# A change to a kernel

A Trainium2 kernel in raw Bass. Each change is traced through the code before it is run; then its result is given, and at the end why.

## The inputs

From the reference program:

~~~python
D_MODEL = 1024
BATCH = 1
SEQ = 256
DEPTH = 1
DEC_BATCH = 8
DEC_SEQ = 1
PAST_LEN = 2048
PAGE_SIZE = 128
N_META = 16
RET_HEADS = 4
RET_DK = 128
RET_DV = 256
RET_QK = RET_HEADS * RET_DK
RET_V = RET_HEADS * RET_DV
CHUNK = 128
LEAD_PAD = (-N_META) % CHUNK
ROPE_BASE = 10000.0
POOL_WINDOWS = (2, 4, 8, 16)
POOL_GROUPS = 4
POOL_GROUP_DIM = D_MODEL // 8
POOL_WIDTH = POOL_GROUPS * POOL_GROUP_DIM
POOL_BUF = max(POOL_WINDOWS) - 1
N_EXPERTS = 32
TOP_K = 4
D_FF = D_MODEL
SWIGLU_LIMIT = 7.0
SWIGLU_ALPHA = 1.702
MOE_BLOCK = 128
EPS = 1e-6
IN_WIDTHS = (RET_QK, RET_QK, RET_V, RET_V, POOL_WIDTH, D_MODEL, D_MODEL)
IN_TOTAL = sum(IN_WIDTHS)
IN_SPLITS = tuple(int(s) for s in np.cumsum(IN_WIDTHS)[:-1])
kernel_name = "gated_retention_pool_moe_step"
_drawn_inputs = setup_inputs
def setup_inputs(seed: int = 0) -> dict:
    key = jax.random.key(seed)
    ks = jax.random.split(key, 24)
    f32 = jnp.float32
    nrm = lambda k, shape, s: jax.random.normal(k, shape, f32) * s
    return {
        "x_prompt": nrm(ks[0], (BATCH, SEQ, D_MODEL), 1.0),
        "x_sample": nrm(ks[1], (DEC_BATCH, DEC_SEQ, D_MODEL), 1.0),
        "state_ret": nrm(ks[2], (DEPTH, DEC_BATCH, RET_HEADS, RET_DK, RET_DV), 0.5),
        "state_pool": nrm(ks[3], (DEPTH, DEC_BATCH, POOL_BUF, POOL_WIDTH), 1.0),
        "meta_tokens": nrm(ks[4], (N_META, D_MODEL), 1.0),
        "norm_mix": 1.0 + nrm(ks[5], (DEPTH, D_MODEL), 0.05),
        "w_in": nrm(ks[6], (DEPTH, D_MODEL, IN_TOTAL), D_MODEL ** -0.5),
        "ret_gn": 1.0 + nrm(ks[7], (DEPTH, RET_V), 0.05),
        "pool_w": nrm(ks[8], (DEPTH, POOL_GROUPS, POOL_GROUP_DIM, POOL_GROUP_DIM), POOL_GROUP_DIM ** -0.5),
        "pool_scale": 1.0 + nrm(ks[9], (DEPTH, POOL_WIDTH), 0.05),
        "w_ret_branch": nrm(ks[10], (DEPTH, RET_V, D_MODEL), RET_V ** -0.5),
        "w_pool_branch": nrm(ks[11], (DEPTH, POOL_WIDTH, D_MODEL), POOL_WIDTH ** -0.5),
        "w_out": nrm(ks[12], (DEPTH, D_MODEL, D_MODEL), D_MODEL ** -0.5),
        "norm_ffn": 1.0 + nrm(ks[13], (DEPTH, D_MODEL), 0.05),
        "w_router": nrm(ks[14], (DEPTH, D_MODEL, N_EXPERTS), D_MODEL ** -0.5),
        "b_router": nrm(ks[15], (DEPTH, N_EXPERTS), 0.01),
        "w_gate_up": nrm(ks[16], (DEPTH, N_EXPERTS, D_MODEL, 2 * D_FF), D_MODEL ** -0.5),
        "b_gate_up": nrm(ks[17], (DEPTH, N_EXPERTS, 2 * D_FF), 0.02),
        "w_down": nrm(ks[18], (DEPTH, N_EXPERTS, D_FF, D_MODEL), D_FF ** -0.5),
        "b_down": nrm(ks[19], (DEPTH, N_EXPERTS, D_MODEL), 0.02),
        "norm_final": 1.0 + nrm(ks[20], (D_MODEL,), 0.05),
    }
def setup_inputs(seed=0):
    import zlib
    import numpy as np
    out = dict(_drawn_inputs(seed))
    spreads = {}
    factors = {'b_gate_up': 5.648, 'b_down': 6.54}
    for name, (base, spread) in spreads.items():
        noise = np.random.default_rng([zlib.crc32(name.encode()), seed]).standard_normal(out[name].shape)
        drawn = base * np.exp(spread * noise) if base else spread * noise
        out[name] = __import__('jax').numpy.asarray(drawn.astype(out[name].dtype))
    for name, factor in factors.items():
        out[name] = (out[name] * factor).astype(out[name].dtype)
    return out
~~~

## The kernel

This version passes the check below. Parts that the changes do not touch are left out, as marked.

~~~python
from contextlib import ExitStack
import numpy as np
import concourse.bass as bass
from concourse import mybir
F32 = mybir.dt.float32
F32R = mybir.dt.float32r
I32 = mybir.dt.int32
U32 = mybir.dt.uint32
ALU = mybir.AluOpType
ACT = mybir.ActivationFunctionType
AX = mybir.AxisListType
P = 128
D = 1024
KD = D // P
WARM = 6
NPR, NS, NM = 256, 8, 16
NT = NPR + NS
NA = NT + NM
H, DK, DV = 4, 128, 256
PG = 4
WINDOWS = (2, 4, 8, 16)
PBUF = 15
NE = 32
# ... lines 24 to 31 left out
UNIT = 2048
SLOT = 2 * UNIT
RING = 8
RING_EARLY = 6
# ... lines 36 to 45 left out
V0, K0, Q0, P0, G0, GA0, GB0 = 0, 8, 12, 16, 20, 28, 36
# ... lines 47 to 76 left out
    last = 0
# ... lines 78 to 83 left out
MIX_SLOTS = 4
C_PB = N_IN // 2
# ... lines 86 to 136 left out
def build(nc, ins, outs):
    x_prompt, x_sample, state_ret, state_pool, meta = (
        ins[n] for n in ("x_prompt", "x_sample", "state_ret", "state_pool", "meta_tokens"))
    y_prompt, y_sample, ret_prompt, pool_prompt, ret_sample, pool_sample = outs
    with ExitStack() as ctx:
        def sem(name):
            return ctx.enter_context(nc.semaphore(name))
# ... lines 144 to 146 left out
        def msb(name, n):
            return sb(name, n, F32, mixer_only)
        ring = sb("ring", RING_EARLY * SLOT)
        def slot(s):
            if s < RING_EARLY:
                return ring[:, s * SLOT:(s + 1) * SLOT]
# ... lines 153 to 158 stand in the diff
            early[0] += n
            assert early[0] <= 8 * UNIT
            return ring[:, o:o + n]
        state_s = in_ring(4 * H * DV).rearrange("p (s h v) -> p s h v", s=4, h=H)
        k_only = in_ring(2 * DK).rearrange("p (s d) -> p s d", s=2)
        rope_x = in_ring(2 * NA).rearrange("p (s t) -> p s t", s=2)
        rope_y = in_ring(2 * NA).rearrange("p (s t) -> p s t", s=2)
        v_T = in_ring(2 * NA).rearrange("p (s t) -> p s t", s=2)
        hist = in_ring(PG * P)
        p_rows = in_ring(PG * P)
        q_only = in_ring(H * NS * 32).rearrange("p (h b c) -> p h b c", h=H, b=NS)
# ... lines 170 to 172 left out
        def const(name):
            o, w = CONST[name]
            return consts[:, o:o + w] if o < N_KEPT else mix_consts[:, o - N_KEPT:o - N_KEPT + w]
        ident, ones = const("ident"), const("ones")
# ... lines 177 to 179 left out
        params = sb("params", 28 + 16 * NE)
        norm_mix, gn_w, pool_scale, norm_ffn = (params[:, a:b] for a, b in ((0, 8), (8, 16), (16, 20), (20, 28)))
        b_gu = params[:, 28:28 + 16 * NE].rearrange("p (e m) -> p e m", e=NE)
        small = sb("small", 136)
        stats = small[:, 0:24].rearrange("p (h s) -> p h s", h=H)
        moments = small[:, 24:32].rearrange("p (h s) -> p h s", h=H)
        spread = small[:, 32:36]
        sumsq, rms, rstd = small[:, 40:44], small[:, 44:47], small[:, 48:51]
# ... lines 188 to 201 left out
        u_T = msb("u_T", KD * NA).rearrange("p (k t) -> p k t", k=KD)
# ... lines 203 to 205 left out
        win_all = msb("win", 2 * (NM + NPR))
        assert KD * NA + vk.shape[1] + N_CONST - N_KEPT + PG * (NM + NPR) + 2 * (NM + NPR) >= (RING - RING_EARLY) * SLOT
        x_kept = msb("x_kept", KD * NA).rearrange("p (k t) -> p k t", k=KD)
        qk = msb("qk", H * NT + H * NA)
        q_T = qk[:, 0:H * NT].rearrange("p (h t) -> p h t", h=H)
        k_T = qk[:, H * NT:].rearrange("p (h t) -> p h t", h=H)
        gate_a = qk[:, 0:KD * NT].rearrange("p (k t) -> p k t", k=KD)
        tok = vk[:, 0:3 * D].rearrange("p (t d) -> p t d", t=3)
        v_tok = vk[:, 0:2 * D].rearrange("p (t v) -> p t v", t=2)
        k_tok = vk[:, 2 * D:2 * D + 2 * H * DK].rearrange("p (t d) -> p t d", t=2)
        small_rows = vk[:, 2 * D + 2 * H * DK:]
        v_few, k_few, k_meta = small_rows[:, 0:DV], small_rows[:, DV:DV + DK], small_rows[:, DV + DK:]
        o_s = normed[:, 2, 0:DV]
# ... lines 219 to 225 stand in the diff
        ret_s = rs.rearrange("p (s h v) -> p s h v", s=2, h=H)
        sc = msb("sc", 2 * H * P)
        scores = sc.rearrange("p (c h i) -> p c h i", c=2, h=H)
        qd_all = msb("qd", 2 * H * P)
        qd = qd_all.rearrange("p (c h i) -> p c h i", c=2, h=H)
        match = qd_all[:, 0:3 * TOPK * NE].rearrange("p (t j e) -> p t j e", t=3, j=TOPK)
        pool_w = msb("pool_w", PG * P).rearrange("p (g e) -> p g e", g=PG)
# ... lines 233 to 239 stand in the diff
        late_ring = sb("late_ring", (RING - RING_EARLY) * SLOT)
        x_T = sb("x_T", KD * P).rearrange("p (k j c) -> p k j c", k=KD, j=2)
        act_T = sb("act_T", 2 * KD * CAP).rearrange("p (j k c) -> p j k c", j=2, k=KD)
        h_raw = sb("h_raw", 2 * D).rearrange("p (j f) -> p j f", j=2)
        hg, hu, hs = (sb(n, KD * CAP).rearrange("p (m c) -> p m c", m=KD) for n in ("hg", "hu", "hs"))
        out_hi, out_lo = sb("out_hi", D, F32R), sb("out_lo", D, F32R)
        one_hot, pair_hot, gated = (sb(n, 3 * P).rearrange("p (t j c) -> p t j c", t=3, j=2)
                                    for n in ("one_hot", "pair_hot", "gated"))
        w_final = sb("w_final", D)
        b_dn = sb("b_dn", D)
# ... lines 250 to 258 left out
        psum = ctx.enter_context(nc.psum_tensor("psum", [P, 8, 512], F32))
# ... lines 260 to 264 left out
        x_in = [sem(f"x_in{t}") for t in range(3)]
        ident_in, consts_in, rows_in, hist_in, misc_in, final_in = (
            sem(n) for n in ("ident_in", "consts_in", "rows_in", "hist_in", "misc_in", "final_in"))
        wmix_in = [sem(f"wmix_in{s}") for s in range(MIX_SLOTS)]
        state_in = [sem(f"state_in{s}") for s in range(4)]
# ... lines 270 to 279 stand in the diff
            sem(n) for n in ("pooled_ready", "k_only_ready", "k_meta_ready", "few_cleared"))
        outer_read, o_s_ready, ret_out = sem("outer_read"), sem("o_s_ready"), sem("ret_out")
        spread_ready, spread_rooted = sem("spread_ready"), sem("spread_rooted")
# ... lines 283 to 289 stand in the diff
                             "place_ready"))
        dve_step, act_step, pool_step = sem("dve_step"), sem("act_step"), sem("pool_step")
        used, half_done = sem("used"), sem("half_done")
        one_hot_ready, pair_hot_ready, gated_ready, gathered, x_ready = (
            sem(n) for n in ("one_hot_ready", "pair_hot_ready", "gated_ready", "gathered", "x_ready"))
        raw_ready, hidden_turned, hidden_took, silu_ready, act_ready = (
            sem(n) for n in ("raw_ready", "hidden_turned", "hidden_took", "silu_ready", "act_ready"))
        gate_biased, gate_clipped, up_clipped = sem("gate_biased"), sem("gate_clipped"), sem("up_clipped")
        down_half, out_ready, out_split, hot_ready = (sem(n) for n in ("down_half", "out_ready", "out_split", "hot_ready"))
        gates_turned, g_T_ready, g_b_ready, scattered, y_added = (
            sem(n) for n in ("gates_turned", "g_T_ready", "g_b_ready", "scattered", "y_added"))
        gated_turned = sem("gated_turned")
        y_first_ready = sem("y_first_ready")
        bias_in, last_in = sem("bias_in"), [sem(f"last_in{i}") for i in range(3)]
        later_in = [sem(f"later_in{i}") for i in range(3)]
        x_second_ready, zeros_ready = sem("x_second_ready"), sem("zeros_ready")
        y_whole, y_kept, y_returned, y_restored = (sem(n) for n in ("y_whole", "y_kept", "y_returned", "y_restored"))
        ffn_in, b_gu_in, gates_ready = (sem(n) for n in ("ffn_in", "b_gu_in", "gates_ready"))
        y_full, y_sq, y_summed, y_weighted, y_rms, y_rstd, y_ready, y_s_ready = (
            sem(n) for n in ("y_full", "y_sq", "y_summed", "y_weighted", "y_rms", "y_rstd", "y_ready", "y_s_ready"))
        class Steps:
            def __init__(self, eng, s):
                self.eng, self.s, self.n, self.base = eng, s, 0, 0
            def __call__(self, ins):
                self.n += 1
                ins.then_inc(self.s, 1)
                return ins
            def wait(self):
                self.eng.wait_ge(self.s, self.n + self.base)
# ... lines 319 to 338 left out
        def load_chunk(sp, chunks, p, c, b=0):
            j, part, k = chunks[c]
            s = chunk_slot(chunks, c, b)
            if part == "gu":
                e = 2 * (0 if chunks is HEAD else p) + j
                src = gu_w[bass.ds(e, 1), :, k, :].rearrange("a p f -> p (a f)")
                sp.dma_start(slot(s), src).then_inc(expert_in[s], 16)
                return
            e, h = 2 * (p - 1 + j) + k % 2, k // 2
            if chunks is not LAST:
                src = dn_w[bass.ds(e, 1), :, h, :].rearrange("a p f -> p (a f)")
                sp.dma_start(slot(s), src).then_inc(expert_in[s], 16)
                return
            final = c == len(LAST) - 1
            for i, n in [(i, 1) for i in range(4)] if final else ((0, 2), (2, 2)):
                for x in range(2):
                    to = chunk_slot(chunks, c - 1 + x, b)
                    src = dn_w[bass.ds(e - 1 + x, 1), :, h, i * D:(i + n) * D].rearrange("a p f -> p (a f)")
                    sp.dma_start(slot(to)[:, i * D:(i + n) * D], src).then_inc(
# ... lines 358 to 360 left out
        def _(sp):
# ... lines 362 to 365 left out
            for t in range(2):
                sp.dma_start(tok[:, t, :], x_prompt[0, t * P:(t + 1) * P, :]).then_inc(x_in[t], 16)
            sp.wait_ge(cleared, 2)
            sp.dma_start(tok[0:NS, 2, :], x_sample.rearrange("b s d -> (b s) d")).then_inc(x_in[2], 16)
            sp.dma_start(tok[NS:NS + NM, 2, :], meta).then_inc(x_in[2], 16)
            def mix_chunk(i):
                kind, c = CHUNKS[i]
                s = i % MIX_SLOTS
                if i >= MIX_SLOTS:
                    sp.wait_ge(tile_done, last_tile(i - MIX_SLOTS) + 1)
                dst = unit(8 + s)
                if kind == "in":
# ... lines 378 to 383 stand in the diff
                else:
                    src = (w_ret if kind == "ret" else w_out)[:, :, c * 256:c * 256 + 256]
                    dst = dst.rearrange("p (k n) -> p k n", k=KD)
# ... lines 387 to 395 stand in the diff
            for s in range(4):
                sp.wait_ge(state_out[s], 32)
            sp.wait_ge(stored, 16 * 3)
            for s in range(2, 4):
                load_chunk(sp, HEAD, None, s)
            for i in range(C_PB, len(CHUNKS)):
                mix_chunk(i)
            sp.wait_ge(dve_took, T_OUT - T_YB)
            for s in range(RING_EARLY, RING):
                load_chunk(sp, HEAD, None, s)
            for s in range(2):
                sp.wait_ge(tile_done, last_tile(len(CHUNKS) - MIX_SLOTS + 2 * s + 1) + 1)
                load_chunk(sp, HEAD, None, 4 + s)
            def stream(r, chunks, p, b=0):
                for c in range(len(chunks)):
                    if chunks is LAST and chunks[c][1] == "dn" and chunks[c][2] % 2 == 0:
                        continue
                    sp.wait_ge(used, chunk_number(r, chunks, p, c) - RING + 1)
# ... lines 414 to 417 left out
            sp.wait_ge(passes_ready, 1)
# ... lines 419 to 428 left out
            sp.wait_ge(y_first_ready, 1)
            sp.dma_start(y_prompt[0, 0:P, :], normed[:, 0, :]).then_inc(y_out, 16)
            sp.wait_ge(y_s_ready, 1)
            sp.dma_start(y_sample.rearrange("b s d -> (b s) d"), normed[0:NS, 2, :]).then_inc(y_out, 16)
            sp.wait_ge(y_out, 16 * 3)
            sp.wait_ge(stored, 16 * 3)
            sp.wait_ge(ret_out, 16)
            for s in range(4):
                sp.wait_ge(state_out[s], 32)
        @block.gpsimd
        def _(pool):
            step = Steps(pool, pool_step)
            nc.gpsimd.memset(small[:, 0:4], 1.0).then_inc(cleared, 1)
            nc.gpsimd.memset(y_sums, 0.0).then_inc(zeroed, 1)
            nc.gpsimd.memset(tok[:, 2, :], 0.0).then_inc(cleared, 1)
            nc.gpsimd.memset(place[:, :, :], FAR).then_inc(zeroed, 1)
            nc.gpsimd.memset(k_few[:, :], 0.0).then_inc(few_cleared, 1)
            nc.gpsimd.memset(q_only[:, :, :, :], 0.0).then_inc(few_cleared, 1)
            pool.wait_ge(wmix_in[0], 16)
# ... lines 448 to 453 stand in the diff
            pool.dma_start(w_router, ins["w_router"].rearrange("l (k p) e -> p (l k) e", p=P)).then_inc(misc_in, 16)
            pool.dma_start(b_router[:, :], ins["b_router"].broadcast_to([P, NE])).then_inc(misc_in, 16)
            pool.dma_start(ffn_pairs.rearrange("p (k i) -> p k i", i=2),
                           ins["norm_ffn"].rearrange("l (k p i) -> p (l k) i", p=P, i=2)).then_inc(ffn_in, 16)
            pool.dma_start(pool_sample[0, :, 0:PBUF - 1, :], state_pool[0, :, 1:PBUF, :]).then_inc(stored, 16)
            def only_k(b):
                if b >= 2:
                    pool.wait_ge(aux_done, AUX_AT[("outer", b - 2)] + 1)
                nc.gpsimd.tensor_scalar(k_only[:, b % 2], k_few, const("of_row")[:, b:b + 1], None,
                                        ALU.mult).then_inc(k_only_ready, 1)
            pool.wait_ge(consts_in, 32)
            pool.wait_ge(aux_took, AUX_AT[("k", 3)] + 1)
            nc.gpsimd.tensor_scalar(k_meta, k_few, const("meta_dec"), None, ALU.mult).then_inc(k_meta_ready, 1)
# ... lines 467 to 469 left out
            for g, w in enumerate(WINDOWS):
                pool.wait_ge(act_took, P0 + g + 1)
                src, lag = p_ext[:, g], 1
                for i in range(g + 1):
                    dst = win[:, i % 2]
                    step(nc.gpsimd.tensor_tensor(dst[:, 2 * lag - 1:n], src[:, 2 * lag - 1:n],
                                                 src[:, lag - 1:n - lag], ALU.add))
                    step.wait()
                    src, lag = dst, 2 * lag
# ... lines 479 to 481 left out
                step.wait()
                step(nc.gpsimd.tensor_scalar(hist_sum[:, g], hist_sum[:, g], 1.0 / w, None, ALU.mult))
                step(nc.gpsimd.tensor_tensor(pooled[:, g, 0:NPR], src[:, NM:n], p_ext[:, g, NM:n], ALU.subtract))
                step.wait()
                nc.gpsimd.tensor_tensor(pooled[:, g, NPR:NT], hist_sum[:, g], p_s[:, g],
                                        ALU.subtract).then_inc(pooled_ready, 1)
            pool.wait_ge(params_ready, 1)
            pool.wait_ge(misc_in, 3 * 16)
            nc.gpsimd.tensor_tensor(w_router, w_router, norm_ffn.rearrange("p (k e) -> p k e", e=1).broadcast_to(
                [P, KD, NE]), ALU.mult).then_inc(router_ready, 1)
# ... lines 492 to 507 left out
            pool.dma_start(pool_sample[0, :, PBUF - 1, :], p_rows[32:32 + NS, :]).then_inc(stored, 16)
# ... lines 509 to 514 left out
            pool.dma_start(b_dn[0:NE, :], ins["b_down"].rearrange("l e d -> (l e) d")).then_inc(bias_in, 16)
            pool.dma_start(w_final[:, :], ins["norm_final"].rearrange("(a d) -> a d", a=1).broadcast_to([P, D])).then_inc(
                final_in, 16)
        @block.tensor
        def _(pe):
            mm = pe.matmul
            def aux(a):
# ... lines 522 to 525 left out
                if kind == "v":
                    j = a[1]
                    pe.wait_ge(act_took, V0 + j + 1)
                    src = v_T[:, j % 2]
# ... lines 530 to 532 left out
                elif kind == "k":
                    j = a[1]
                    pe.wait_ge(roped, j + 1)
                    src = k_T[:, j]
# ... lines 537 to 549 left out
                elif kind == "s_meta":
                    pe.wait_ge(k_meta_ready, 1)
                    for h in range(H):
                        few = slice(32 * h, 32 * h + NS + NM)
# ... lines 554 to 579 left out
                elif kind == "outer":
                    b = a[1]
                    pe.wait_ge(k_only_ready, b + 1)
                    for h in range(H):
                        few = slice(32 * h, 32 * h + NS + NM)
# ... lines 585 to 612 left out
            def add_last_logits():
                d = KD - 1
                pe.wait_ge(dve_took, T_OUT + d - T_YB + 1)
                for t in (0, 2, 1):
                    c0, n = TILES[t]
                    last = mm(psum[0:n, 3, t * NE:(t + 1) * NE], y_T[:, d, c0:c0 + n], w_router[:, d], start=False,
                              stop=False)
                last.then_inc(logits_done, 1)
            def add_squares(of, final):
                for t in range(3):
                    last = mm(psum[:, 3, 3 * NE + t:3 * NE + t + 1], of[:, t * P:(t + 1) * P], ones[:, 0:1], start=False,
                              stop=final and t == 2)
                return last
            pe.wait_ge(few_cleared, 1)
# ... lines 627 to 647 stand in the diff
                o = psum[:, n % 3]
                if n < N_IN:
# ... lines 650 to 656 stand in the diff
                        pe.wait_ge(misc_in, 3 * 16)
                    g = n - T_POOL
                    pe.wait_ge(pooled_ready, g + 1)
                    mm(o[:, 0:NT], pool_w[:, g], pooled[:, g], start=True, stop=True).then_inc(tile_done, 1)
                    continue
                elif n < T_YA:
                    d = n - T_YB
                    i, cols, x, width, nk = C_PB + d // 4, (d % 4) * P, pooled, NT, PG
                    w = unit(8 + i % MIX_SLOTS).rearrange("p (k n) -> p k n", k=PG)
                    if d == 0:
                        pe.wait_ge(act_took, T_YB)
                else:
                    d = n - (T_YA if n < T_OUT else T_OUT)
                    i = (C_RET if n < T_OUT else C_OUT) + d // 2
                    cols, width, nk = (d % 2) * P, NT, KD
                    x = z_T if n < T_OUT else gate_a
                    w = unit(8 + i % MIX_SLOTS).rearrange("p (k n) -> p k n", k=KD)
                    if n == T_YA:
# ... lines 675 to 689 stand in the diff
                        add_parts((0, 1, 2, 3))
# ... lines 691 to 696 stand in the diff
                    read_state(n - 25)
            fold_parts()
            pe.wait_ge(y_squared, KD - 1)
            add_squares(squares_sum, False)
            add_last_logits()
            pe.wait_ge(y_squared, KD)
            add_squares(squares_last, True).then_inc(squares_summed, 1)
            for t, (c0, n) in enumerate(TILES):
                for d in range(KD):
                    last = pe.transpose(banks((4, 6, 0)[t], 2)[0:n, d * P:(d + 1) * P], y_T[:, d, c0:c0 + n], ident)
# ... lines 707 to 716 left out
            mm(psum[:, 2, 2 * NE:3 * NE], ones, chosen[:, 1], start=False, stop=True).then_inc(placed, 1)
# ... lines 718 to 974 left out
                finish(passes)
        @block.scalar
        def _(act_e):
            step = Steps(act_e, act_step)
# ... lines 979 to 997 stand in the diff
                if n < K0:
                    if n >= 2:
                        act_e.wait_ge(aux_done, AUX_AT[("v", n - 2)] + 1)
                    last = nc.scalar.copy(v_T[:, n % 2], ps[:, 0:NA])
                elif n < P0:
                    j = n - K0
                    if j >= 2:
                        act_e.wait_ge(roped, j - 1)
                    w = NA if n < Q0 else NT
                    nc.scalar.copy(rope_y[0:64, j % 2, 0:w], ps[64:128, 0:w])
# ... lines 1008 to 1020 left out
                elif n < N_IN:
                    if n == GB0:
                        act_e.wait_ge(aux_done, AUX_AT[("outer", NS - 1)] + 1)
# ... lines 1024 to 1028 left out
                if n in ROOT_AFTER:
# ... lines 1030 to 1032 left out
                    A(spread[:, 0:heads], moments[:, 0:heads, 1], ACT.Sqrt, bias=const("eps")[:, 0:1]).then_inc(
# ... lines 1034 to 1036 left out
            nc.scalar.copy(logit_parts[:, :], psum[:, 7, 0:NT]).then_inc(parts_took, 1)
            act_e.wait_ge(squares_summed, 1)
            A(rms, psum[:, 3, 3 * NE:3 * NE + 3], ACT.Sqrt, bias=const("eps")[:, 0:1], scale=1.0 / D).then_inc(rms_done, 1)
            act_e.wait_ge(zeroed, 6)
            act_e.wait_ge(rstd_ready, 2)
            for t, (_, n) in enumerate(TILES):
                act_e.wait_ge(y_turned, t + 1)
                A(normed[0:n, t], banks((4, 6, 0)[t], 2)[0:n], ACT.Copy, scale=rstd[0:n, t:t + 1]).then_inc(xn_ready, 1)
            def exponents():
                act_e.wait_ge(neg_ready, 1)
                for t, (_, n) in enumerate(TILES):
                    A(expd[0:n, t], logits[0:n, t], ACT.Exp, bias=neg_top[0:n, t:t + 1]).then_inc(exp_ready, 1)
                A(sumsq[0:1, 0:1], sumsq[0:1, 0:1], ACT.Silu).then_inc(out_split, 1)
            def take_hidden(r, p, j, last):
                act_e.wait_ge(half_done, NE * r + 2 * p + j + 1)
                nc.scalar.copy(h_raw[:, j, 0:512], psum[:, 2 * j]).then_inc(raw_ready, 1)
                act_e.wait_ge(used, last + 1)
                nc.scalar.copy(h_raw[:, j, 512:D], psum[:, 2 * j + 1]).then_inc(raw_ready, 1)
            def silu(r, p, j):
                act_e.wait_ge(gate_clipped, NE * r + 2 * p + j + 1)
                A(hs[:, :, :], hg[:, :, :], ACT.Silu, scale=ALPHA).then_inc(silu_ready, 1)
            def take_gates(r, p, bank, gate):
                act_e.wait_ge(gated_turned, NPAIR * r + p + 1)
                A(g_T[:, :], psum[:, bank, 0:NT], ACT.Copy, accum_out=gate).then_inc(g_T_ready, 1)
            def take_down(r, p, last, gate):
                act_e.wait_ge(down_half, NPAIR * r + p + 1)
                act_e.wait_ge(g_T_ready, NPAIR * r + p + 1)
                A(out_hi[:, 0:512], psum[:, 4], ACT.Copy, scale=gate).then_inc(out_ready, 1)
                act_e.wait_ge(used, last + 1)
                A(out_hi[:, 512:D], psum[:, 5], ACT.Copy, scale=gate).then_inc(out_ready, 1)
# ... lines 1067 to 1069 left out
            def one_pass(r, known=None):
# ... lines 1071 to 1073 left out
                nc.scalar.copy(g_b[0:NE, :], psum[0:NE, 3, 0:NT]).then_inc(g_b_ready, 1)
# ... lines 1075 to 1098 left out
            def finish(passes):
                for i, (n, t) in enumerate(Y_HALVES):
# ... lines 1101 to 1103 left out
                    A(y_squares[t][0:rows_n, c], y_tok(t)[0:rows_n, c], ACT.Square,
                      accum_out=y_sums[0:rows_n, 3 * n + t:3 * n + t + 1]).then_inc(y_sq, 1)
                act_e.wait_ge(y_summed, 1)
                A(rms, y_sum, ACT.Sqrt, bias=const("eps")[:, 0:1], scale=1.0 / D).then_inc(y_rms, 1)
                act_e.wait_ge(y_weighted, 6)
                act_e.wait_ge(y_rstd, 1)
                A(normed[:, 1], normed[:, 1], ACT.Copy, scale=rstd[:, 1:2]).then_inc(y_ready, 1)
# ... lines 1111 to 1115 left out
            with act_e.Else():
                with act_e.Fori(0, NPASS - 1) as past:
                    r = past + 1
                    with act_e.If(passes > r):
                        act_e.wait_ge(y_whole, r)
                        for t, (_, n) in enumerate(TILES):
                            nc.scalar.copy(y_rows[t][0:n], y_tok(t)[0:n]).then_inc(y_kept, 1)
# ... lines 1123 to 1125 left out
        def _(dve):
            V = nc.vector
            step = Steps(dve, dve_step)
            def aux(a):
                i = AUX_AT[a]
                dve.wait_ge(aux_done, i + 1)
                kind, bank = a[0], AUX_BANKS[a][0]
# ... lines 1133 to 1142 stand in the diff
                    V.tensor_scalar(k_tok[:, :, c], ps[:, 0:2 * P].rearrange("p (t c) -> p t c", t=2),
                                    const("k_dec")[:, j:j + 1], None, ALU.mult)
                    if j == 0:
                        dve.wait_ge(few_cleared, 1)
                    last = V.tensor_copy(k_few[32 * j:32 * j + NS + NM], ps[0:NS + NM, 2 * P:3 * P])
                elif kind == "b_gu":
                    last = V.tensor_copy(params[:, 28:28 + 512].rearrange("p (r i) -> p i r", i=4),
                                         ps.rearrange("p (i r) -> p i r", i=4))
                elif kind == "hist":
                    for g, w in enumerate(WINDOWS):
# ... lines 1153 to 1177 left out
                elif kind == "z_s":
# ... lines 1179 to 1182 left out
                    step.wait()
# ... lines 1184 to 1190 left out
            def group_norm(i, ps, heads):
                for h in range(heads):
                    step(V.bn_stats(stats[:, h], ps[:, h * DV:(h + 1) * DV]))
                step.wait()
                for h in range(heads):
                    last = V.bn_aggr(moments[:, h], stats[:, h])
                last.then_inc(spread_ready, 1)
                dve.wait_ge(spread_rooted, i + 1)
                step(V.reciprocal(spread[:, 0:heads], spread[:, 0:heads]))
                step.wait()
                for h in range(heads):
# ... lines 1202 to 1230 stand in the diff
                    dve.wait_ge(act_took, n + 1)
                    if j == 0:
                        dve.wait_ge(consts_in, 32)
                    s = DK ** -0.5 if j < H else 1.0
                    w = NA if j < H else NT
                    x, y = rope_x[:, j % 2, 0:w], rope_y[:, j % 2, 0:w]
                    step(V.scalar_tensor_tensor(x, x, s, const("cos")[:, 0:w], ALU.mult, ALU.mult))
                    step(V.scalar_tensor_tensor(y, y, s, const("sin")[:, 0:w], ALU.mult, ALU.mult))
                    step.wait()
                    if j < H:
                        V.tensor_tensor(k_T[:, j], x, y, ALU.add).then_inc(roped, 1)
                    else:
# ... lines 1243 to 1247 left out
                        V.tensor_tensor(q_T[:, h], x[:, 0:NT], y[:, 0:NT], ALU.add).then_inc(roped, 1)
                        if h == H - 1:
                            dve.wait_ge(roped, 8)
                elif T_YB <= n < T_YA:
# ... lines 1252 to 1254 left out
                    V.tensor_tensor(gate_b[:, d], psum[:, n % 3, 0:NT], gate_b[:, d], ALU.mult).then_inc(dve_took, 1)
                elif T_YA <= n:
# ... lines 1257 to 1261 left out
                    step.wait()
                    V.tensor_tensor(gate_a[:, d], gate_a[:, d], gate_b[:, d], ALU.add).then_inc(dve_took, 1)
                for a in AUX_AFTER[n]:
                    aux(a)
                if n == 33:
                    dve.wait_ge(outer_read, NS)
                    group_norm(2, psum[:, 3, 0:DV], 1).then_inc(o_s_ready, 1)
            for n in range(T_OUT, T_END):
# ... lines 1270 to 1273 left out
                V.tensor_tensor(y_T[:, d], psum[:, n % 3, 0:NT], x_kept[:, d, 0:NT], ALU.add).then_inc(dve_took, 1)
                dve.wait_ge(dve_took, n - T_YB + 1)
                if 0 < d < KD - 1:
                    step(V.tensor_tensor(squares_last[:, 0:NT], y_T[:, d], y_T[:, d], ALU.mult))
                    step.wait()
                    V.tensor_tensor(squares_sum[:, 0:NT], squares_sum[:, 0:NT], squares_last[:, 0:NT], ALU.add).then_inc(y_squared, 1)
                    dve.wait_ge(y_squared, d + 1)
                else:
                    V.tensor_tensor((squares_last if d else squares_sum)[:, 0:NT], y_T[:, d], y_T[:, d], ALU.mult).then_inc(y_squared, 1)
            dve.wait_ge(rms_done, 2)
            V.reciprocal(rstd, rms).then_inc(rstd_ready, 1)
            dve.wait_ge(rstd_ready, 2)
# ... lines 1286 to 1289 left out
            step.wait()
            for t, (_, n) in enumerate(TILES):
                step(V.max(top[0:n, t], logits[0:n, t]))
            step.wait()
            for t, (_, n) in enumerate(TILES):
                step(V.max_index(top_i[0:n, t], top[0:n, t], logits[0:n, t]))
            step.wait()
# ... lines 1297 to 1376 left out
            def bias(e, m0):
# ... lines 1378 to 1498 left out
def kernel(**inputs):
# ... lines 1500 to 1505 left out
    ins = {n[3:]: nc.dram_tensor(n, a.shape, F32, kind="ExternalInput").ap() for n, a in arrays.items()}
# ... lines 1507 to 1510 left out
~~~

## The check

Each version is built for the chip and then run in the instruction-level simulator with its race detector on. The run must end, and the outputs must be finite and agree with the reference within bounds. A version can fail by a data race, a semaphore race, a deadlock, NaN or inf, wrong values, a read of memory that it has not written, or a refusal by the build. The simulator fills memory that was never written with NaN and refuses most reads of bytes that still belong to an earlier tile.

## Change 1, to the kernel above

~~~diff
--- before.py
+++ after.py
@@ -153,6 +153,8 @@
             return late_ring[:, (s - RING_EARLY) * SLOT:(s - RING_EARLY + 1) * SLOT]
         def unit(u):
             return ring[:, u * UNIT:(u + 1) * UNIT]
+        x_raw = ring[:, 0:KD * NA].rearrange("p (k t) -> p k t", k=KD)
+        assert KD * NA <= SLOT
         early = [4 * UNIT]
         def in_ring(n):
             o = early[0]
@@ -219,7 +221,6 @@
         gate_b = vk[:, 0:KD * NT].rearrange("p (k t) -> p k t", k=KD)
         p_ext = p_ext_all.rearrange("p (g t) -> p g t", g=PG)
         win = win_all.rearrange("p (s t) -> p s t", s=2)
-        rstd_row = win_all[:, 0:NA]
         pooled = msb("pooled", PG * NT).rearrange("p (g t) -> p g t", g=PG)
         rs = msb("rs", 2 * H * DV)
         rows = rs[:, 0:D]
@@ -233,7 +234,9 @@
         w_router = msb("w_router", KD * NE).rearrange("p (k e) -> p k e", k=KD)
         b_router = msb("b_router", NE)
         logit_parts = msb("logit_parts", NT)
-        squares = qk[:, D:2 * D]
+        first_stats = msb("first_stats", 36 + 6)
+        row_stats = first_stats[:, 0:36].rearrange("p (t n s) -> p t n s", t=3, n=2)
+        row_moments = first_stats[:, 36:42].rearrange("p (t s) -> p t s", t=3)
         squares_last, squares_sum = (sc[:, a:a + 3 * P] for a in (0, 3 * P))
         both_squares = sc[:, 0:6 * P]
         mixer_only.close()
@@ -270,10 +273,13 @@
         state_out = [sem(f"state_out{s}") for s in range(4)]
         expert_in = [sem(f"expert_in{s}") for s in range(RING)]
         stored, y_out = sem("stored"), sem("y_out")
-        cleared, sq_done, rms_done, rstd_ready, rstd_turned, rstd_row_ready = (
-            sem(n) for n in ("cleared", "sq_done", "rms_done", "rstd_ready", "rstd_turned", "rstd_row_ready"))
+        cleared, sq_done, rms_done, rstd_ready, rstd_turned = (
+            sem(n) for n in ("cleared", "sq_done", "rms_done", "rstd_ready", "rstd_turned"))
         params_turned, params_ready, x_turned, u_ready, kept = (
             sem(n) for n in ("params_turned", "params_ready", "x_turned", "u_ready", "kept"))
+        norm_in, norm_turned, norm_ready, few_turned, raw_scaled, few_scaled, first_half_in = (
+            sem(n) for n in ("norm_in", "norm_turned", "norm_ready", "few_turned", "raw_scaled", "few_scaled",
+                             "first_half_in"))
         tile_done, act_took, dve_took = sem("tile_done"), sem("act_took"), sem("dve_took")
         aux_done, aux_took, roped = sem("aux_done"), sem("aux_took"), sem("roped")
         pooled_ready, k_only_ready, k_meta_ready, few_cleared = (
@@ -283,7 +289,7 @@
         zeroed = sem("zeroed")
         y_squared, y_turned, xn_ready, router_ready, totals_done = (
             sem(n) for n in ("y_squared", "y_turned", "xn_ready", "router_ready", "totals_done"))
-        squares_summed, sq_few = sem("squares_summed"), sem("sq_few")
+        squares_summed = sem("squares_summed")
         parts_done, parts_took = sem("parts_done"), sem("parts_took")
         logits_done, neg_ready, exp_ready, chosen_ready, placed, passes_ready, place_ready = (
             sem(n) for n in ("logits_done", "neg_ready", "exp_ready", "chosen_ready", "placed", "passes_ready",
@@ -378,6 +384,9 @@
                     cols = PROJ[c] * P
                     src = w_in[:, :, cols:cols + 2 * P]
                     dst = dst.rearrange("p (k n) -> p k n", k=KD)
+                    if i == 0:
+                        sp.dma_start(dst[:, 0:KD // 2], src[:, 0:KD // 2]).then_inc(first_half_in, 16)
+                        dst, src = dst[:, KD // 2:], src[:, KD // 2:]
                 elif kind == "pb":
                     src = w_pb[:, :, c * 512:c * 512 + 512]
                     dst = dst.rearrange("p (k n) -> p k n", k=PG)
@@ -387,9 +396,11 @@
                 sp.dma_start(dst, src).then_inc(wmix_in[s], 16)
             for i in range(C_PB):
                 mix_chunk(i)
-                if i == 1:
+                if i == MIX_SLOTS - 1:
                     sp.dma_start(mix_consts[:, :], ins["consts"][:, N_KEPT:]).then_inc(consts_in, 16)
                     sp.dma_start(consts[:, EARLY:], ins["consts"][:, EARLY:N_KEPT]).then_inc(consts_in, 16)
+                if i == MIX_SLOTS + 3:
+                    sp.wait_ge(u_ready, KD)
                 if i in (MIX_SLOTS + 3, MIX_SLOTS + 5):
                     load_chunk(sp, HEAD, None, (i - MIX_SLOTS - 3) // 2)
             sp.wait_ge(o_s_ready, 1)
@@ -448,6 +459,7 @@
             bg = ins["b_gate_up"].rearrange("l e (m p) -> (l e m) p", p=4 * P)
             pool.dma_start(rows[:, P:5 * P], bg).then_inc(b_gu_in, 16)
             pool.dma_start(hist[0:NS * PBUF, :], state_pool.rearrange("l b t c -> (l b t) c")).then_inc(hist_in, 16)
+            pool.wait_ge(wmix_in[MIX_SLOTS - 1], 16)
             for b in range(4):
                 pool.dma_start(state_s[:, b], state_ret[0, b].rearrange("h d v -> d h v")).then_inc(state_in[b], 16)
             pool.dma_start(pool_w, ins["pool_w"].rearrange("l g c e -> c (l g) e")).then_inc(misc_in, 16)
@@ -627,21 +639,31 @@
             for _ in range(WARM):
                 mm(psum[:, 7, 0:P], k_few, k_few, start=True, stop=True)
             pe.wait_ge(ident_in, 16)
-            for t in range(3):
-                pe.wait_ge(x_in[t], 32 if t == 2 else 16)
+            few = NS + NM
+            for t in range(2):
+                pe.wait_ge(x_in[t], 16)
                 for k in range(KD):
-                    last = pe.transpose(psum[:, k, t * P:(t + 1) * P], tok[:, t, k * P:(k + 1) * P], ident)
-                    if t == 2:
+                    last = pe.transpose(psum[:, 4 + k // 2, (2 * (k % 2) + t) * P:(2 * (k % 2) + t + 1) * P],
+                                        tok[:, t, k * P:(k + 1) * P], ident)
+                    if t == 1:
                         last.then_inc(x_turned, 1)
-            pe.wait_ge(kept, 1)
-            pe.wait_ge(rstd_ready, 1)
-            for t, n in enumerate((P, P, NS + NM)):
-                last = mm(psum[:, 0, t * P:t * P + n], rstd[:, t:t + 1].broadcast_to([P, P]), ident[:, 0:n], start=True,
-                          stop=True)
-            last.then_inc(rstd_turned, 1)
-            pe.wait_ge(rows_in, 4 * 16)
-            pe.wait_ge(kept, 2)
-            pe.transpose(psum[:, 1, 0:28], rows[0:28, 0:P], ident[0:28, 0:28]).then_inc(params_turned, 1)
+                if t == 0:
+                    pe.wait_ge(norm_in, 16)
+                    pe.transpose(psum[:, 2, 0:KD], rows[0:KD, 0:P], ident[0:KD, 0:KD]).then_inc(norm_turned, 1)
+            pe.wait_ge(x_in[2], 32)
+            for k in range(KD):
+                last = pe.transpose(psum[:, 3, k * few:(k + 1) * few], tok[0:few, 2, k * P:(k + 1) * P],
+                                    ident[0:few, 0:few])
+            last.then_inc(few_turned, 1)
+            def turn_roots():
+                pe.wait_ge(kept, 5)
+                pe.wait_ge(rstd_ready, 1)
+                for t, n in enumerate((P, P, few)):
+                    last = mm(psum[:, 3, t * P:t * P + n], rstd[0:n, t:t + 1].broadcast_to([n, P]), ident[0:n, 0:n],
+                              start=True, stop=True)
+                last.then_inc(rstd_turned, 1)
+                pe.wait_ge(rows_in, 3 * 16)
+                pe.transpose(psum[:, 3, 384:384 + 28], rows[0:28, 0:P], ident[0:28, 0:28]).then_inc(params_turned, 1)
             for n in range(T_END):
                 if n >= 3:
                     wait_taken(pe, n - 3)
@@ -650,7 +672,7 @@
                     i, width = n // 2, (NA if n < Q0 or P0 <= n < G0 else NT)
                     w = unit(8 + i % MIX_SLOTS).rearrange("p (k n) -> p k n", k=KD)
                     cols = (n % 2) * P
-                    x, nk = u_T, KD
+                    x, nk = x_raw if n < K0 else u_T, KD
                 elif n < T_YB:
                     width, nk = NT, 1
                     if n == T_POOL:
@@ -675,15 +697,20 @@
                         pe.wait_ge(aux_took, AUX_AT[("z", 7)] + 1)
                     if n == T_OUT:
                         pe.wait_ge(dve_took, T_OUT - T_YB)
-                pe.wait_ge(wmix_in[i % MIX_SLOTS], 16 * (i // MIX_SLOTS + 1))
-                if n == 0:
-                    pe.wait_ge(rstd_row_ready, 1)
-                if n == 1:
-                    pe.wait_ge(params_ready, 1)
-                    pe.wait_ge(kept, KD)
+                if n > 0:
+                    pe.wait_ge(wmix_in[i % MIX_SLOTS], 16 * (i // MIX_SLOTS + 1))
+                else:
+                    pe.wait_ge(first_half_in, 16)
+                    pe.wait_ge(few_scaled, 1)
+                if n == 2:
+                    pe.wait_ge(norm_ready, 1)
+                if n == K0:
+                    pe.wait_ge(u_ready, KD)
                 for k in range(nk):
                     if n == 0:
-                        pe.wait_ge(u_ready, k + 1)
+                        if k == KD // 2:
+                            pe.wait_ge(wmix_in[0], 16)
+                        pe.wait_ge(raw_scaled, k + 1)
                     last = mm(o[:, 0:width], w[:, k, cols:cols + P], x[:, k, 0:width], start=k == 0, stop=k == nk - 1)
                     if n == T_OUT + 4 and k == nk // 2 - 1:
                         pe.wait_ge(router_ready, 1)
@@ -691,6 +718,8 @@
                     if n == T_OUT + 7 and k == nk // 2 - 1:
                         add_parts((4, 5, 6)).then_inc(parts_done, 1)
                 last.then_inc(tile_done, 1)
+                if n == 0:
+                    turn_roots()
                 for a in AUX_AFTER[n]:
                     aux(a)
                 if 25 <= n < 25 + NS:
@@ -979,19 +1008,18 @@
             A = nc.scalar.activation
             act_e.dma_start(consts[:, 0:EARLY], ins["consts"][:, 0:EARLY]).then_inc(ident_in, 16)
             for o, name, n in ((0, "norm_mix", 8), (8, "ret_gn", 8), (16, "pool_scale", 4), (20, "norm_ffn", 8)):
-                act_e.dma_start(rows[o:o + n, 0:P], ins[name].rearrange("l (a p) -> (l a) p", p=P)).then_inc(rows_in, 16)
+                act_e.dma_start(rows[o:o + n, 0:P], ins[name].rearrange("l (a p) -> (l a) p", p=P)).then_inc(
+                    rows_in if o else norm_in, 16)
             act_e.wait_ge(cleared, 1)
             step(A(small[:, 1:2], small[:, 0:1], ACT.Sqrt))
-            for t in range(2):
-                act_e.wait_ge(x_in[t], 16)
-                A(squares, tok[:, t], ACT.Square, accum_out=sumsq[:, t:t + 1]).then_inc(sq_done, 1)
-                act_e.wait_ge(sq_done, t + 1)
-            act_e.wait_ge(sq_few, 1)
+            act_e.wait_ge(norm_ready, 1)
+            for k in range(KD):
+                act_e.wait_ge(x_turned, k // 2 * 2 + 2)
+                A(x_raw[:, k, 0:NPR], psum[:, 4 + k // 2, (k % 2) * NPR:(k % 2 + 1) * NPR], ACT.Copy,
+                  scale=norm_mix[:, k:k + 1]).then_inc(raw_scaled, 1)
             act_e.wait_ge(ident_in, 16)
-            A(rms, sumsq[:, 0:3], ACT.Sqrt, bias=const("eps")[:, 0:1], scale=1.0 / D).then_inc(rms_done, 1)
-            for k in range(KD):
-                act_e.wait_ge(x_turned, k + 1)
-                nc.scalar.copy(x_kept[:, k], psum[:, k, 0:NA]).then_inc(kept, 1)
+            act_e.wait_ge(sq_done, 1)
+            A(rms, sumsq[:, 0:3], ACT.Sqrt, bias=const("eps")[:, 0:1]).then_inc(rms_done, 1)
             for n in range(T_YB):
                 act_e.wait_ge(tile_done, n + 1)
                 ps = psum[:, n % 3]
@@ -1133,10 +1161,11 @@
                 ps = banks(bank)
                 if kind == "v":
                     c = slice(a[1] * P, (a[1] + 1) * P)
-                    V.tensor_copy(v_tok[:, :, c], ps[:, 0:2 * P].rearrange("p (t c) -> p t c", t=2))
+                    V.tensor_tensor(v_tok[:, :, c], ps[:, 0:2 * P].rearrange("p (t c) -> p t c", t=2),
+                                    rstd[:, 0:2].rearrange("p (t c) -> p t c", c=1).broadcast_to([P, 2, P]), ALU.mult)
                     h, v = a[1] // 2, a[1] % 2
-                    last = V.tensor_copy(v_few[32 * h:32 * h + NS + NM, v * P:(v + 1) * P],
-                                         ps[0:NS + NM, 2 * P:3 * P])
+                    last = V.tensor_scalar(v_few[32 * h:32 * h + NS + NM, v * P:(v + 1) * P],
+                                           ps[0:NS + NM, 2 * P:3 * P], rstd[0:NS + NM, 2:3], None, ALU.mult)
                 elif kind == "k":
                     j = a[1]
                     c = slice(j * P, (j + 1) * P)
@@ -1202,29 +1231,45 @@
                     last = V.tensor_scalar(normed[:, i, h * DV:(h + 1) * DV], ps[:, h * DV:(h + 1) * DV],
                                            moments[:, h, 0:1], spread[:, h:h + 1], ALU.subtract, ALU.mult)
                 return last
-            dve.wait_ge(x_in[2], 32)
+            few = NS + NM
+            for t in range(2):
+                dve.wait_ge(x_in[t], 16)
+                for n in range(2):
+                    step(V.bn_stats(row_stats[:, t, n], tok[:, t, n * 512:(n + 1) * 512]))
+                if t == 0:
+                    dve.wait_ge(norm_turned, 1)
+                    V.tensor_copy(norm_mix, psum[:, 2, 0:KD]).then_inc(norm_ready, 1)
+            dve.wait_ge(norm_ready, 1)
+            dve.wait_ge(few_turned, 1)
+            V.tensor_tensor(x_raw[:, :, NPR:NA], psum[:, 3, 0:KD * few].rearrange("p (k c) -> p k c", k=KD),
+                            norm_mix.rearrange("p (k c) -> p k c", c=1).broadcast_to([P, KD, few]),
+                            ALU.mult).then_inc(few_scaled, 1)
             for n in range(2):
-                step(V.bn_stats(stats[:, 2 + n], tok[:, 2, n * 512:(n + 1) * 512]))
-            step.wait()
-            step(V.bn_aggr(moments[:, 0], stats[:, 2:4].rearrange("p n s -> p (n s)")))
-            step.wait()
-            step(V.tensor_tensor(moments[:, 1, 0:1], moments[:, 0, 0:1], moments[:, 0, 0:1], ALU.mult))
-            step.wait()
-            step(V.tensor_tensor(moments[:, 1, 0:1], moments[:, 1, 0:1], moments[:, 0, 1:2], ALU.add))
-            step.wait()
-            V.tensor_scalar(sumsq[:, 2:3], moments[:, 1, 0:1], float(D), None, ALU.mult).then_inc(sq_few, 1)
+                step(V.bn_stats(row_stats[:, 2, n], tok[:, 2, n * 512:(n + 1) * 512]))
+            step.wait()
+            for t in range(3):
+                step(V.bn_aggr(row_moments[:, t], row_stats[:, t].rearrange("p n s -> p (n s)")))
+            step.wait()
+            step(V.tensor_tensor(sumsq[:, 0:3], row_moments[:, :, 0], row_moments[:, :, 0], ALU.mult))
+            step.wait()
+            V.tensor_tensor(sumsq[:, 0:3], sumsq[:, 0:3], row_moments[:, :, 1], ALU.add).then_inc(sq_done, 1)
+            V.tensor_copy(x_kept[:, :, NPR:NA], psum[:, 3, 0:KD * few].rearrange("p (k c) -> p k c", k=KD)).then_inc(
+                kept, 1)
+            for k in range(0, KD, 2):
+                dve.wait_ge(raw_scaled, k + 2)
+                V.tensor_copy(x_kept[:, k:k + 2, 0:NPR], psum[:, 4 + k // 2].rearrange("p (k c) -> p k c", k=2)).then_inc(
+                    kept, 1)
             dve.wait_ge(rms_done, 1)
             V.reciprocal(rstd, rms).then_inc(rstd_ready, 1)
+            dve.wait_ge(params_turned, 1)
+            V.tensor_copy(params[:, 8:28], psum[:, 3, 384 + 8:384 + 28]).then_inc(params_ready, 1)
             dve.wait_ge(rstd_turned, 1)
-            V.tensor_copy(rstd_row, psum[:, 0, 0:NA]).then_inc(rstd_row_ready, 1)
-            dve.wait_ge(params_turned, 1)
-            V.tensor_copy(params[:, 0:28], psum[:, 1, 0:28]).then_inc(params_ready, 1)
-            dve.wait_ge(rstd_row_ready, 1)
-            dve.wait_ge(params_ready, 1)
             for k in range(KD):
-                dve.wait_ge(kept, k + 1)
-                V.scalar_tensor_tensor(u_T[:, k], x_kept[:, k], norm_mix[:, k:k + 1], rstd_row, ALU.mult,
-                                       ALU.mult).then_inc(u_ready, 1)
+                dve.wait_ge(raw_scaled, k + 1)
+                if k == 0:
+                    dve.wait_ge(few_scaled, 1)
+                V.tensor_tensor(u_T[:, k], x_raw[:, k], psum[:, 3, 0:NA], ALU.mult).then_inc(u_ready, 1)
+            dve.wait_ge(rstd_ready, 1)
             for n in range(T_OUT):
                 if K0 <= n < P0:
                     j = n - K0
~~~

### Trace

1. Hunks in order.
- `x_raw` becomes a view of `ring[:, 0:KD*NA]`, which lies in slot 0.
- `rstd_row` is removed.
- `squares` gives way to `first_stats` (42 floats), viewed as `row_stats` and `row_moments`.
- Semaphores: seven are added; `rstd_row_ready` and `sq_few` are removed.
- SP: chunk 0 is split into `first_half_in` and `wmix_in[0]`. The consts loads move to i = 3. `u_ready` ≥ 8 is awaited at i = 7.
- Pool: waits on `wmix_in[3]` ≥ 16 before the state loads.
- PE start: prompt transposes go to banks 4–7, norm rows to bank 2, few rows to bank 3. `turn_roots` writes bank 3.
- PE tile loop: tiles n < 8 read `x_raw`; waits are reworked; `turn_roots` follows tile 0.
- ACT: `norm_in` is split from `rows_in`; scaled copies fill `x_raw`; the first `rms` loses `scale`.
- DVE aux "v": multiplies by `rstd`.
- DVE start: statistics, `x_raw` few columns, `x_kept`, `params[:, 8:28]`, and `u_T` from bank 3.

2. `x_raw` spans 8·280 = 2240 floats, below `SLOT` 4096; `in_ring` starts at 8192. Can the expert load into slot 0 overwrite it early? SP waits `u_ready` ≥ 8, and `mix_chunk(7)` waits for the last tile of chunk 3, tile 7 by `i = n // 2`, the last PE reader. ACT writes columns 0:256 and DVE 256:280 of every k before those reads. Both readers are covered, if `chunk_slot` gives 0 for c = 0; that function is left out.

3. Prompt transposes: k = 0 writes bank 4 at 0 and 128, k = 1 at 256 and 384; k = 7 writes bank 7 at 256 and 384. ACT reads `(k % 2) * NPR`, which matches. It waits `x_turned` ≥ 2, 2, 4, 4, 6, 6, 8, 8, so the bank's last write has completed. DVE reads bank 4 + k/2 after `raw_scaled` ≥ 2, 4, 6, 8, after both ACT reads. No two engines share those banks at once.

4. Bank 2: transposed after `norm_in` 16, copied after `norm_turned`; tile 2 waits `norm_ready`. Bank 0 and bank 1 no longer have an earlier user. DMA counts are `norm_in` 16 and `rows_in` 48, equal to `3 * 16`.

5. Bank 3, first use: 8·24 = 192 columns. DVE reads it in the `few_scaled` product and the `x_kept` copy. `turn_roots` waits `kept` ≥ 5; DVE increments once plus four times, giving 5. PE passed `few_scaled` ≥ 1 at n = 0. The overwrite is ordered behind both reads.

6. Bank 3, second use. PE issues three matmuls into columns 0:128, 128:256, 256:280 with `rstd_turned` on the last, then `pe.wait_ge(rows_in, 3 * 16)` and the transpose into 384:412 with `params_turned`. Can DVE read `psum[:, 3, 0:NA]` while that transpose writes the bank? DVE first does `dve.wait_ge(params_turned, 1)`, then `dve.wait_ge(rstd_turned, 1)`. Every PE write is complete before any read. Each `start=True` clears only bits; the Trainium skill, "PSUM — Partial Sum Buffer", states that unwritten bytes keep their data.

7. Bank 3, next writer. DVE reads it until `u_ready` = 8; PE waits for that only at n = 8. In tiles 1–7 PE runs aux ("v", j), whose bank comes from `AUX_BANKS`, and whose wait for that bank stands in lines 522–525. Both are left out, so nothing is concluded. The same holds for banks 4–7, though `kept` ≥ 5 and `raw_scaled` ≥ 8 precede the first aux there.

8. Statistics. `bn_stats` on tok[:, 2] follows `few_turned` ≥ 1, which PE raises after `x_in[2]` ≥ 32; SP issued those loads after `cleared` ≥ 2, so the memset is ordered too. `step.wait()` separates stats, aggregates, square and add. `sumsq` holds mean² + variance, the mean square, so dropping `scale=1.0 / D` is consistent. Zero rows give sqrt(eps), finite. `bn_stats` length 512 and output 6 match `stats`. `row_moments[:, :, 0]` is a stride-2 SBUF read on DVE, element-aligned.

9. Values. `rstd[0:n, t]` broadcast against `ident[0:n, 0:n]` puts rstd of token j in column j. `u_T = x_raw · rstd` equals the old formula with one PSUM input only. V tiles carry no rstd until aux "v", where tokens sit on partitions: `rstd[:, 0:2]` and `rstd[0:24, 2:3]` match. `dve.wait_ge(rstd_ready, 1)` orders the read after the reciprocal. The tensor input is in PSUM and the scalar in SBUF. `v_T` has no other printed reader. `x_kept` order (k, 256 columns) matches step 3.

10. `params`: `norm_mix` is written under `norm_ready`, awaited by ACT and DVE. Columns 8:28 come from bank 3 offset 392. Pool waits `params_ready` before `norm_ffn`. PE's removed `params_ready` wait guarded bank 1, which is no longer used for params.

11. `tok` shares `vk` with `v_tok` and `v_few`. The aux "v" writes to `v_tok` need the readers of `tok[:, 0]` and `tok[:, 1]` done. PE transposes completed (`x_turned`, `few_turned` chains), and DVE's `bn_stats` are behind `step.wait()`. ACT no longer reads `tok`.

12. Removed wait `kept` on DVE: later reads of `x_kept` at `T_OUT` follow `aux_done` waits on PE, which passed `kept` ≥ 5. That chain orders them.

13. Weights: tile 0 waits `first_half_in` for k 0–3 and `wmix_in[0]` ≥ 16 at k = 4. One DMA per chunk still increments `wmix_in`, so 16·(i//4+1) holds. Pool's `wmix_in[3]` ≥ 16: chunk 7 into that slot needs tile 7, and chunk 3 is the only increment before. Could Pool be late, after a second increment? A threshold of 16 is still met by the completed first DMA, and the existing wait on `wmix_in[0]` has that form. That likeness alone does not close it; the closing fact is that the second DMA is issued only after PE saw 16 and finished tile 7.

14. Deadlock. DVE `kept` needs `raw_scaled`, which needs `norm_ready` and `x_turned`, both earlier. ACT `rms` needs `sq_done`, raised before DVE's `kept` loop. `rstd_ready` follows, releasing `turn_roots`, then `u_ready`. ACT's tile loop comes after `rms`. SP chunks 4–7 need tiles 1–7, none of which waits on consts in printed lines, and consts are issued at i = 3 without blocking. No cycle appears. The later `rms_done` 2 and `rstd_ready` 2 still count correctly. The mixer's tensors grow 168 bytes per partition; the total cannot be formed.

15. Weighing: no printed line yields a certain fault. The riskiest new access is DVE's read of `psum[:, 3, 0:NA]` beside PE's params transpose into that bank, closed by `dve.wait_ge(params_turned, 1)`. The residual risk is an aux write to bank 3 before `u_ready` = 8, decided in lines left out. The forecast is a pass.

Verdict before the run: it passes the check (chance of passing: 66 in 100).

### Result

The version passed the check. It also gave the right result on a Trainium2 chip.

## Why change 1 passed

A near version failed with a data race:

~~~text
PsumBankConflict: PSUM bank conflict (core 0): Activation READ(psum) and the earlier PE WRITE(psum) both use PSUM bank 4, partitions 0-31, and nothing orders them: the earlier instruction is PE instruction #17 and engine Activation is only synchronized with PE instructions through #16.
Prior Instruction I-913 :  PE Matmult out=[dt.float32@psum_set+2432:[[4096, 128], [1, 128]]] in=[dt.float32@consts_set:[[524, 128], [1, 128]], dt.float32@vk_set+1152:[[3584, 128], [1, 128]]] start_tensor_calc=True stop_tensor_calc=True is_transpose=True tile_size=(128, 128) tile_position=(0, 0)  update:S[x_turned]++1
[cut]
~~~

From that version to this one:

~~~diff
--- before.py
+++ after.py
@@ -1015,5 +1015,5 @@
             act_e.wait_ge(norm_ready, 1)
             for k in range(KD):
-                act_e.wait_ge(x_turned, k + 1)
+                act_e.wait_ge(x_turned, k // 2 * 2 + 2)
                 A(x_raw[:, k, 0:NPR], psum[:, 4 + k // 2, (k % 2) * NPR:(k % 2 + 1) * NPR], ACT.Copy,
                   scale=norm_mix[:, k:k + 1]).then_inc(raw_scaled, 1)
@@ -1257,5 +1257,5 @@
                 kept, 1)
             for k in range(0, KD, 2):
-                dve.wait_ge(x_turned, k + 2)
+                dve.wait_ge(raw_scaled, k + 2)
                 V.tensor_copy(x_kept[:, k:k + 2, 0:NPR], psum[:, 4 + k // 2].rearrange("p (k c) -> p k c", k=2)).then_inc(
                     kept, 1)
~~~

The easiest place to break is PSUM banks 4–7. The new transposes pack two values of k into one bank: `psum[:, 4 + k // 2, ...]`. The Trainium skill, "PSUM — Partial Sum Buffer", states that two different engines on one bank and quadrant collide even at disjoint columns, reads against reads included.

With `x_turned` ≥ `k + 1`, ACT's first copy reads bank 4, columns 0:256, after one increment. The next transpose (k = 1, t = 1) writes columns 384:512 of that bank and may still be running. The message names that pair: a PE transpose into bank 4 that increments `x_turned`, PE instruction #17, against an Activation read ordered only through #16. Its output offset 2432 is 4·512 + 384. The passing wait `k // 2 * 2 + 2` gives 2, 2, 4, 4, 6, 6, 8, 8, so the bank's last write has completed before ACT reads.

The second differing line keeps DVE off the same bank. `dve.wait_ge(raw_scaled, k + 2)` starts the `x_kept` copy after both ACT copies from that bank. With `x_turned` there, nothing orders the ACT and DVE reads; by the skill page that is a collision as well, not run on its own.

The trace in hindsight. Step 3 decided it: it ran both waits by hand, 2, 2, 4, 4, 6, 6, 8, 8 and 2, 4, 6, 8, the two lines the near version lacked. Step 15 ranked bank 3 as riskiest, while the near version broke at bank 4. Step 2 rested on the left-out `chunk_slot`, step 7 on `AUX_BANKS` and the aux waits, step 14 on a space total that could not be formed. The pass settles these for the check: it reported no conflict on bank 3 or slot 0, and the build found room.

To carry over. When a change packs several PE outputs into one PSUM bank and quadrant, check that each reader waits for the last write there, not just for its own columns, or that the later write waits for the reader. Check also that ScalarE and VectorE reads of that bank are ordered against each other.
